# A change to a kernel

A Trainium2 kernel in raw Bass. Each change is traced through the code before it is run; then its result is given, and at the end why.

## The inputs

From the reference program:

~~~python
D_MODEL = 1024
BATCH = 1
SEQ = 512
DEPTH = 1
N_META = 16
HEAD_DIM = 64
FOX_HEADS = 8
FOX_WIDTH = FOX_HEADS * HEAD_DIM
RWKV_HEADS = 8
RWKV_WIDTH = RWKV_HEADS * HEAD_DIM
DECAY_LORA = 64
AAA_LORA = 64
GATE_LORA = 160
ATTN_BLOCK = 128
PEER_HEADS = 8
PEER_QDIM = 256
N_KEYS = 128
N_EXPERTS = N_KEYS * N_KEYS
PEER_TOPK = 16
PEER_CHUNK = 128
NORM_EPS = 1e-6
RWKV_GN_EPS = 64e-5
MASK_VALUE = -1e30
FOX_COLS = 3 * FOX_WIDTH + FOX_HEADS
RWKV_COLS = 3 * RWKV_WIDTH + DECAY_LORA + AAA_LORA + GATE_LORA
GATE_COLS = 2 * D_MODEL
IN_COLS = FOX_COLS + RWKV_COLS + GATE_COLS
kernel_name = 'fox_rwkv7_peer_hybrid_block'
_drawn_inputs = setup_inputs
def setup_inputs(seed: int = 0) -> dict:
    key = jax.random.key(seed)
    ks = iter(jax.random.split(key, 32))
    L = DEPTH
    def nrm(shape, scale):
        return scale * jax.random.normal(next(ks), shape, jnp.float32)
    def uni(shape, lo, hi):
        return jax.random.uniform(next(ks), shape, jnp.float32, lo, hi)
    return {
        'x': nrm((BATCH, SEQ, D_MODEL), 1.0),
        'meta_tokens': nrm((N_META, D_MODEL), 1.0),
        'norm1_g': 1.0 + nrm((L, D_MODEL), 0.02),
        'w_in': nrm((L, D_MODEL, IN_COLS), D_MODEL ** -0.5),
        'fox_q_norm': 1.0 + nrm((L, FOX_HEADS, HEAD_DIM), 0.02),
        'fox_k_norm': 1.0 + nrm((L, FOX_HEADS, HEAD_DIM), 0.02),
        'fox_f_bias': 4.0 + nrm((L, FOX_HEADS), 0.5),
        'rwkv_mu': uni((L, RWKV_COLS), 0.0, 1.0),
        'rwkv_w0': uni((L, RWKV_WIDTH), -6.0, -1.0),
        'rwkv_w_up': nrm((L, DECAY_LORA, RWKV_WIDTH), 0.1),
        'rwkv_a0': nrm((L, RWKV_WIDTH), 0.1),
        'rwkv_a_up': nrm((L, AAA_LORA, RWKV_WIDTH), 0.5 * AAA_LORA ** -0.5),
        'rwkv_g_up': nrm((L, GATE_LORA, RWKV_WIDTH), GATE_LORA ** -0.5),
        'rwkv_k_k': 0.85 + nrm((L, RWKV_WIDTH), 0.05),
        'rwkv_k_a': 1.0 + nrm((L, RWKV_WIDTH), 0.05),
        'rwkv_r_k': nrm((L, RWKV_HEADS, HEAD_DIM), 0.1),
        'rwkv_ln_g': 1.0 + nrm((L, RWKV_WIDTH), 0.02),
        'rwkv_ln_b': nrm((L, RWKV_WIDTH), 0.02),
        'w_branch_fox': nrm((L, FOX_WIDTH, D_MODEL), FOX_WIDTH ** -0.5),
        'w_branch_rwkv': nrm((L, RWKV_WIDTH, D_MODEL), RWKV_WIDTH ** -0.5),
        'w_out': nrm((L, D_MODEL, D_MODEL), D_MODEL ** -0.5),
        'norm2_g': 1.0 + nrm((L, D_MODEL), 0.02),
        'peer_w_q': nrm((L, D_MODEL, PEER_HEADS * PEER_QDIM), D_MODEL ** -0.5),
        'peer_sub_k1': nrm((L, N_KEYS, PEER_QDIM // 2), (PEER_QDIM // 2) ** -0.5),
        'peer_sub_k2': nrm((L, N_KEYS, PEER_QDIM // 2), (PEER_QDIM // 2) ** -0.5),
        'peer_u': nrm((L, N_EXPERTS, D_MODEL), D_MODEL ** -0.5),
        'peer_v': nrm((L, N_EXPERTS, D_MODEL), 0.5),
    }
def setup_inputs(seed=0):
    import zlib
    import numpy as np
    out = dict(_drawn_inputs(seed))
    spreads = {}
    factors = {'fox_q_norm': 5.257, 'fox_k_norm': 5.183, 'rwkv_ln_g': 2.832, 'rwkv_ln_b': 2.907}
    for name, (base, spread) in spreads.items():
        noise = np.random.default_rng([zlib.crc32(name.encode()), seed]).standard_normal(out[name].shape)
        drawn = base * np.exp(spread * noise) if base else spread * noise
        out[name] = __import__('jax').numpy.asarray(drawn.astype(out[name].dtype))
    for name, factor in factors.items():
        out[name] = (out[name] * factor).astype(out[name].dtype)
    return out
~~~

## The kernel

This version passes the check below. Parts that the changes do not touch are left out, as marked.

~~~python
from contextlib import ExitStack
import numpy as np
import concourse.bass as bass
from concourse import mybir
F32 = mybir.dt.float32
F32R = mybir.dt.float32r
BF16 = mybir.dt.bfloat16
U32 = mybir.dt.uint32
ALU = mybir.AluOpType
ACT = mybir.ActivationFunctionType
AX = mybir.AxisListType
P = 128
# ... lines 13 to 16 left out
T = N_META + SEQ
TH = T // 2
HD = 64
NH = 8
W5 = NH * HD
NP4 = W5 // P
NQ = SEQ // P
CONSTS = ("ident", "blockones", "blockmean", "ones")
# ... lines 25 to 44 left out
TOPK = 16
# ... lines 46 to 60 left out
def norm_and_project(nc, d, keep):
    cols, zT = keep["cols"], keep["zT"]
    with ExitStack() as ctx:
        def sb(name, shape, dt=F32):
            return ctx.enter_context(nc.sbuf_tensor(name, shape, dt))
        def sem(name):
            s = ctx.enter_context(nc.semaphore(name))
            keep["spent"].append(s.num)
            return s
# ... lines 70 to 80 left out
        loaded = sem("loaded")
# ... lines 82 to 106 left out
        def _(sp):
            sp.dma_start(cols[:], d["cols"]).then_inc(loaded, 16)
            sp.dma_start(keep["ones"][:], d["ones"]).then_inc(loaded, 16)
# ... lines 110 to 117 left out
            for name in CONSTS:
                if name != "ones":
                    sp.dma_start(keep[name][:], d[name]).then_inc(loaded, 16)
            sp.wait_ge(loaded, 16 * (1 + len(CONSTS)))
        @block.scalar
        def _(act):
# ... lines 124 to 129 left out
            act.wait_ge(loaded, 32)
# ... lines 131 to 163 left out
                split(n, n)
            dve.wait_ge(rooted, 2)
            def x_low(k):
                dve.wait_ge(x_hi, k + 1)
                nc.vector.tensor_tensor(xl[:, k], sq[:, k], xh[:, k].bitcast(F32), ALU.subtract).then_inc(x_lo, 1)
            for k in range(KD):
                nc.vector.scalar_tensor_tensor(out=sq[:, k], in0=hT[:, k], scalar=cols[:, C_G1 + k:C_G1 + k + 1],
                                               in1=rstd[:], op0=ALU.mult, op1=ALU.mult).then_inc(scaled, 1)
                if k >= 1:
                    x_low(k - 1)
            x_low(KD - 1)
            def evac(n, s):
                dve.wait_ge(z_done, n + 1)
                nc.vector.tensor_copy(zT[:, n, TH:T], ps[:, 2 * s + 1, 0:TH]).then_inc(evac_b, 1)
            evac(0, 0)
            split(2, 2)
            evac(1, 1)
            with dve.Fori(3, 39, 3) as n0:
                for s in range(3):
                    split(n0 + s, s)
                    evac(n0 + (s - 1), (s - 1) % 3)
            for n in range(39, NZ):
                split(n, n % 3)
                evac(n - 1, (n - 1) % 3)
            evac(NZ - 1, (NZ - 1) % 3)
        @block.tensor
        def _(pe):
            pe.wait_ge(loaded, 32)
            for k in range(KD):
                pe.wait_ge(squared, k + 1)
                for half in range(2):
                    mm = nc.tensor.matmul(ps_ms[:, half, 0:TH], keep["ones"][:], sq[:, k, half * TH:(half + 1) * TH],
                                          start=(k == 0), stop=(k == KD - 1))
            mm.then_inc(summed, 1)
            def tile(n, s):
                pe.wait_ge(w_lo, n + 1)
                if isn(n, 3):
                    pe.wait_ge(evac_a, n - 2)
                    pe.wait_ge(evac_b, n - 2)
                for k in range(KD):
                    if isinstance(n, int) and n == 0:
                        pe.wait_ge(x_lo, k + 1)
                    for half in range(2):
                        t = slice(half * TH, (half + 1) * TH)
                        mm = matmul3(nc, ps[:, 2 * s + half, 0:TH], (wh[:, s, k], wl[:, s, k]),
                                     (xh[:, k, t], xl[:, k, t]), k == 0, k == KD - 1)
                mm.then_inc(z_done, 1)
            loop(pe, tile)
class Chain:
    def __init__(self, eng, sem, base=0):
        self.eng, self.sem, self.base, self.n = eng, sem, base, 0
    def __call__(self, instruction):
        self.n += 1
        instruction.then_inc(self.sem, 1)
        self.eng.wait_ge(self.sem, self.base + self.n)
def fox_attention(nc, d, keep):
    zT, cols, yfT = keep["zT"], keep["cols"], keep["yfT"]
    UNITS = [(u // NQ, u % NQ) for u in range(2 * NQ)]
    NU = len(UNITS)
    KQ = HD + 2
    NT = 2 * NP4
    TILES = [(n // 2, n % 2) for n in range(NT)]
    keys = [N_META + P * (i + 1) for i in range(NQ)]
    def pieces(a, b):
        return [(a, b)] if b <= 512 or a >= 512 else [(a, 512), (512, b)]
    def wait(eng, sem, value):
        if not isinstance(value, int) or value > 0:
            eng.wait_ge(sem, value)
    def pairs(eng, pair):
        pair(0)
        with eng.Fori(1, NP4 - 1) as it:
            pair(it)
        pair(NP4 - 1)
    def shifts(it):
        return range(NP4) if not isinstance(it, int) or it < NP4 - 1 else range(NSHIFT % NP4)
    with ExitStack() as ctx:
        def sb(name, shape, dt=F32):
            return ctx.enter_context(nc.sbuf_tensor(name, shape, dt))
        def sem(name):
            s = ctx.enter_context(nc.semaphore(name))
# ... lines 244 to 249 stand in the diff
        rqk = sb("rqk", [P, NP4, T])
        qk = sb("qk", [P, NH, 2, T])
        qcur = sb("qcur", [P, 2, T])
        vtok = sb("vtok", [P, NP4, 5, P])
        vcur = sb("vcur", [P, 5, P])
        pr = sb("pr", [P, 2, T])
        ptS = sb("ptS", [P, 2, 5, P])
        nmx = sb("nmx", [P, 2])
        rsum = sb("rsum", [P, 2])
        rinv = sb("rinv", [P, 2])
        diff = sb("diff", [P, NP4, T])
        def rstd(n):
            return (rqk, diff)[n // NP4][:, n % NP4]
        s_ps = ctx.enter_context(nc.psum_tensor("s_ps", [P, 2, 1024], F32))
        pt_ps = ctx.enter_context(nc.psum_tensor("pt_ps", [P, 1024], F32))
# ... lines 265 to 274 stand in the diff
            sp.dma_start(mask[:], d["mask"]).then_inc(loaded, 16)
            sp.wait_ge(rows_made, 2)
            for h in range(NH):
                sp.dma_start(qk[HD:HD + 1, h, 0], cum[h:h + 1]).then_inc(gate_rows, 16)
                sp.dma_start(qk[HD + 1:HD + 2, h, 1], ncum[h:h + 1]).then_inc(gate_rows, 16)
# ... lines 280 to 285 stand in the diff
            def pair(it):
                wait(pool, scores, it * NU)
                nc.gpsimd.tensor_copy(qcur[0:KQ], qk[0:KQ, bass.ds(it * 2, 2), 0]).then_inc(q_copied, 1)
                wait(pool, pv_done, it * NU)
                nc.gpsimd.tensor_copy(vcur[:, 0:4], vtok[:, it, 0:4]).then_inc(v_copied, 1)
                nc.gpsimd.tensor_copy(vcur[0:16, 4], vtok[0:16, it, 4]).then_inc(v_copied, 1)
                wait(pool, shifted, it * NP4)
                for i in shifts(it):
                    z = zT[:, it * NP4 + (ZR + i)]
                    nc.gpsimd.tensor_tensor(diff[:, i, 0:1], keep["eps"][:, 3:4], z[:, 0:1],
                                            ALU.subtract).then_inc(diffed, 1)
                    nc.gpsimd.tensor_tensor(diff[:, i, 1:T], z[:, 0:T - 1], z[:, 1:T], ALU.subtract).then_inc(diffed, 1)
            pairs(pool, pair)
        @block.scalar
        def _(act):
            act.wait_ge(steps, 1)
            link = Chain(act, act_steps)
            link(nc.scalar.activation(fg[:, 1], fg[:, 0], ACT.Abs))
            link(nc.scalar.activation(fg[:, 1], fg[:, 1], ACT.Exp, scale=-1.0))
            link(nc.scalar.activation(fg[:, 2], fg[:, 1], ACT.Ln, bias=1.0))
            def square(n):
                m, j = TILES[n]
                if n >= 2:
                    act.wait_ge(summed, n - 1)
                nc.scalar.activation(sqk[:, n % 2], zT[:, (ZQ, ZK)[j] + m], ACT.Square).then_inc(squares, 1)
            square(0)
            for n, (m, j) in enumerate(TILES):
                if n + 1 < NT:
                    square(n + 1)
                act.wait_ge(summed, n + 1)
                nc.scalar.activation(rstd(n), s_ps[:, n % 2].rearrange("p (a b) -> p a b", a=2)[:, :, 0:TH], ACT.Ln,
                                     bias=keep["eps"][:, 1 - j:2 - j], scale=(1.0, 1.0 / HD)[j]).then_inc(roots, 1)
            for n in range(NT):
                act.wait_ge(roots, NT + n)
                nc.scalar.activation(rstd(n), rstd(n), ACT.Exp, scale=-0.5).then_inc(roots, 1)
            for m in range(NP4):
                act.wait_ge(v_turned, m + 1)
                nc.scalar.copy(vtok[:, m, 0:4], pt_ps[:, 0:512]).then_inc(v_ready, 1)
                nc.scalar.copy(vtok[0:16, m, 4], pt_ps[0:16, 512:640]).then_inc(v_ready, 1)
            def pair(it):
                def exp(u):
                    n, b = keys[UNITS[u][1]], u % 2
                    act.wait_ge(maxed, it * NU + u + 1)
                    wait(act, turned, it * NU + (u - 1))
                    wait(act, normed, it * NU + (u - 1))
                    nc.scalar.activation(pr[:, b, 0:n], s_ps[:, b, 0:n], ACT.Exp, bias=nmx[:, b:b + 1],
                                         scale=1.0, accum_out=rsum[:, b:b + 1]).then_inc(expd, 1)
                def pt_out(u):
                    i, b = UNITS[u][1], u % 2
                    act.wait_ge(turned, it * NU + u + 1)
                    wait(act, pv_done, it * NU + (u - 1))
                    nc.scalar.copy(ptS[:, b, 0:i + 1], pt_ps[:, 0:P * (i + 1)]).then_inc(pt_ready, 1)
                    nc.scalar.copy(ptS[0:16, b, i + 1], pt_ps[0:16, 512:640]).then_inc(pt_ready, 1)
                exp(0)
                for u in range(NU):
                    if u + 1 < NU:
                        exp(u + 1)
                    pt_out(u)
            pairs(act, pair)
        @block.vector
        def _(dve):
            link = Chain(dve, steps)
            link(nc.vector.tensor_scalar(fg[:, 0], zT[0:NH, ZFG], cols[0:NH, C_FB:C_FB + 1], None, ALU.add))
            link(nc.vector.tensor_scalar(fg[:, 3], fg[:, 0], 0.0, None, ALU.min))
            dve.wait_ge(act_steps, 3)
            link(nc.vector.tensor_tensor(fg[:, 3], fg[:, 3], fg[:, 2], ALU.subtract))
            link(nc.vector.memset(fg[:, 2], 0.0))
            link(nc.vector.tensor_tensor_scan(cum, fg[:, 3], fg[:, 2], 0.0, ALU.add, ALU.add))
            nc.vector.tensor_scalar(ncum, cum, -1.0, None, ALU.mult).then_inc(rows_made, 1)
            for n, (m, j) in enumerate(TILES):
                dve.wait_ge(roots, NT + n + 1)
                for e in range(2):
                    r, c0 = slice(e * HD, e * HD + HD), (C_QN, C_KN)[j] + m
                    nc.vector.scalar_tensor_tensor(out=qk[0:HD, 2 * m + e, j], in0=zT[r, (ZQ, ZK)[j] + m],
                                                   scalar=cols[r, c0:c0 + 1], in1=rstd(n)[r], op0=ALU.mult,
                                                   op1=ALU.mult).then_inc(qk_ready, 1)
            prepared = link.n
            def values_out(it):
                dve.wait_ge(pv_done, it * NU + NU)
                nc.vector.tensor_copy(yfT[:, it], pv_ps[:]).then_inc(y_out, 1)
            def pair(it):
                link = Chain(dve, steps, it * NU + prepared)
                def row_max(u):
                    n, b = keys[UNITS[u][1]], u % 2
                    dve.wait_ge(scores, it * NU + u + 1)
                    nc.vector.reduce_max(nmx[:, b:b + 1], s_ps[:, b, 0:n], AX.X, negate=True).then_inc(maxed, 1)
                def norm(u):
                    n, b = keys[UNITS[u][1]], u % 2
                    dve.wait_ge(expd, it * NU + u + 1)
                    link(nc.vector.reciprocal(rinv[:, b:b + 1], rsum[:, b:b + 1]))
                    nc.vector.tensor_scalar(pr[:, b, 0:n], pr[:, b, 0:n], rinv[:, b:b + 1], None,
                                            ALU.mult).then_inc(normed, 1)
                def shift(i):
                    dve.wait_ge(diffed, it * 2 * NP4 + 2 * i + 2)
                    nc.vector.scalar_tensor_tensor(out=zT[:, it * NP4 + (ZR + i)], in0=diff[:, i],
                                                   scalar=cols[:, bass.ds(it * NP4 + (C_MU + i), 1)],
                                                   in1=zT[:, it * NP4 + (ZR + i)], op0=ALU.mult,
                                                   op1=ALU.add).then_inc(shifted, 1)
                row_max(0)
                for u in range(NU):
                    if u + 1 < NU:
                        row_max(u + 1)
                    norm(u)
                    if u % 2 and u // 2 in shifts(it):
                        shift(u // 2)
                    if u == 0 and not (isinstance(it, int) and it == 0):
                        values_out(it - 1)
            pairs(dve, pair)
            values_out(NP4 - 1)
        @block.tensor
        def _(pe):
            for n in range(NT):
                pe.wait_ge(squares, n + 1)
                if n >= 2:
                    pe.wait_ge(roots, n - 1)
                for half in range(2):
                    mm = nc.tensor.matmul(s_ps[:, n % 2, half * 512:half * 512 + TH], keep["blockones"][:],
                                          sqk[:, n % 2, half * TH:half * TH + TH], start=True, stop=True)
                mm.then_inc(summed, 1)
            for m in range(NP4):
                if m >= 1:
                    pe.wait_ge(v_ready, 2 * m)
                for j in range(4):
                    nc.tensor.transpose(pt_ps[:, j * P:j * P + P], zT[:, ZV + m, j * P:j * P + P], keep["ident"][:])
                nc.tensor.transpose(pt_ps[0:16, 512:640], zT[:, ZV + m, 512:T], keep["ident"][:]).then_inc(v_turned, 1)
            def score(it, u):
                (e, i), b = UNITS[u], u % 2
                n, q0 = keys[i], N_META + P * i
                if u == 0:
                    pe.wait_ge(q_copied, it + 1)
                wait(pe, expd, it * NU + (u - 1))
                for x, y in pieces(0, n):
                    x0 = max(x, n - P)
                    kt = qk[0:KQ, it * 2 + e, 1]
# ... lines 420 to 426 stand in the diff
                def turn(u):
                    i, b = UNITS[u][1], u % 2
                    pe.wait_ge(normed, it * NU + u + 1)
                    wait(pe, pt_ready, it * 2 * NU + 2 * u)
                    for j in range(i + 1):
                        nc.tensor.transpose(pt_ps[:, j * P:j * P + P], pr[:, b, j * P:j * P + P], keep["ident"][:])
                    nc.tensor.transpose(pt_ps[0:16, 512:640], pr[:, b, (i + 1) * P:(i + 1) * P + 16],
                                        keep["ident"][:]).then_inc(turned, 1)
                def values(u):
                    (e, i), b = UNITS[u], u % 2
                    out = pv_ps[e * HD:e * HD + HD, i * P:i * P + P]
                    if u == 0:
                        pe.wait_ge(v_copied, it * 2 + 2)
                        wait(pe, y_out, it)
                    pe.wait_ge(pt_ready, it * 2 * NU + 2 * u + 2)
                    for j in range(i + 2):
                        k = P if j <= i else 16
                        mm = nc.tensor.matmul(out, vcur[0:k, j, e * HD:e * HD + HD], ptS[0:k, b, j],
                                              start=(j == 0), stop=(j == i + 1))
                    mm.then_inc(pv_done, 1)
                for u in range(NU):
                    turn(u)
                    if u + 2 < NU:
                        score(it, u + 2)
# ... lines 451 to 457 stand in the diff
            pe.wait_ge(v_ready, 2 * NP4)
            pairs(pe, pair)
def rwkv_inputs(nc, d, keep):
    zT, cols = keep["zT"], keep["cols"]
    L, Lx, kk, ka, bonus, g = (keep[n] for n in ("L", "Lx", "kk", "ka", "bonus", "g"))
    with ExitStack() as ctx:
        def sb(name, shape, dt=F32):
            return ctx.enter_context(nc.sbuf_tensor(name, shape, dt))
        def sem(name):
            return ctx.enter_context(nc.semaphore(name))
        tanh_w = sb("tanh_w", [HD, T])
        wa_up = sb("wa_up", [P, W5])
        g_up = sb("g_up", [P, 2, W5])
        reset = sb("reset", [P, T])
        a = sb("a_rate", [P, 2, T])
        sq = sb("r_sq", [P, 2, T])
        rk = sb("r_rk", [P, 2, T])
        rn = sb("r_rn", [P, NP4, T])
        lora_ps = ctx.enter_context(nc.psum_tensor("lora_ps", [P, 3, 2, 512], F32))
        sum_ps = ctx.enter_context(nc.psum_tensor("sum_ps", [P, 2, 512], F32))
        def squares_bank(m):
            return (sum_ps[:], lora_ps[:, 2])[m % 2][:, :, 0:TH]
        loaded = sem("r_loaded")
        squashed = sem("r_squashed")
        lora_done = sem("r_lora_done")
        lora_out = sem("r_lora_out")
        kk_raw = sem("r_kk_raw")
        squared = sem("r_squared")
        summed = sem("r_summed")
        bounded = sem("r_bounded")
        inverted = sem("r_inverted")
        rk_ready = sem("r_rk_ready")
        rk_summed = sem("r_rk_summed")
        bonus_out = sem("r_bonus_out")
        steps = sem("r_steps")
        block = ctx.enter_context(nc.Block())
        @block.sync
        def _(sp):
            sp.dma_start(wa_up[:], d["wa_up"]).then_inc(loaded, 16)
            sp.dma_start(g_up[:], d["g_up"]).then_inc(loaded, 16)
            sp.dma_start(reset[:], d["reset"]).then_inc(loaded, 16)
        @block.vector
        def _(dve):
            def col(c, m):
                return cols[:, c + m:c + m + 1]
            for m in range(NP4):
                nc.vector.tensor_scalar(kk[:, m], zT[:, ZRK + m], col(C_KK, m), None, ALU.mult).then_inc(kk_raw, 1)
            for m in range(NP4):
                dve.wait_ge(summed, m + 1)
                nc.vector.tensor_scalar(rn[:, m], squares_bank(m), 1e-24, None, ALU.max).then_inc(bounded, 1)
            link = Chain(dve, steps)
            dve.wait_ge(kk_raw, NP4)
            dve.wait_ge(inverted, NP4 + 1)
            link(nc.vector.tensor_tensor(kk[:], kk[:], rn[:], ALU.mult))
            def bonus_of(m):
                dve.wait_ge(rk_summed, m + 1)
                nc.vector.tensor_tensor(bonus[:, m], sum_ps[:, :, 0:TH], zT[:, ZRV + m], ALU.mult).then_inc(bonus_out, 1)
            dve.wait_ge(loaded, 48)
            for m in range(NP4):
                r, k, am = zT[:, ZR + m], zT[:, ZRK + m], a[:, m % 2]
                dve.wait_ge(lora_out, 3 * m + 3)
                link(nc.vector.tensor_scalar(Lx[:, m], L[:, m], -float(np.exp(-0.5)), None, ALU.mult))
                link(nc.vector.tensor_tensor_scan(L[:, m], reset[:], Lx[:, m], 0.0, ALU.mult, ALU.add))
                link(nc.vector.tensor_tensor(Lx[:, m], L[:, m], Lx[:, m], ALU.subtract))
                link(nc.vector.tensor_scalar(ka[:, m], am, 1.0, col(C_KA, m), ALU.subtract, ALU.mult))
                link(nc.vector.scalar_tensor_tensor(out=k, in0=ka[:, m], scalar=1.0, in1=k, op0=ALU.add, op1=ALU.mult))
                link(nc.vector.tensor_tensor(ka[:, m], kk[:, m], am, ALU.mult))
                nc.vector.scalar_tensor_tensor(out=rk[:, m % 2], in0=r, scalar=col(C_RK, m), in1=k, op0=ALU.mult,
                                               op1=ALU.mult).then_inc(rk_ready, 1)
                if m >= 1:
                    bonus_of(m - 1)
            bonus_of(NP4 - 1)
        @block.scalar
        def _(act):
            nc.scalar.activation(tanh_w[:], zT[0:HD, ZWA], ACT.Tanh).then_inc(squashed, 1)
            nc.scalar.activation(zT[:, ZGD], zT[:, ZGD], ACT.Sigmoid).then_inc(squashed, 1)
            nc.scalar.activation(zT[32:64, ZFG], zT[32:64, ZFG], ACT.Sigmoid).then_inc(squashed, 1)
            def square(m):
                act.wait_ge(kk_raw, m + 1)
                if m >= 2:
# ... lines 538 to 556 left out
        def _(pe):
# ... lines 558 to 567 left out
            pe.wait_ge(loaded, 48)
            pe.wait_ge(squashed, 3)
            pe.wait_ge(bounded, NP4)
            def lora(m):
# ... lines 572 to 574 left out
                for half in range(2):
                    t = slice(half * TH, half * TH + TH)
                    nc.tensor.matmul(lora_ps[:, 0, half, 0:TH], wa_up[0:HD, c], tanh_w[:, t], start=True, stop=True)
                    nc.tensor.matmul(lora_ps[:, 1, half, 0:TH], wa_up[HD:P, c], zT[HD:P, ZWA, t], start=True, stop=True)
# ... lines 579 to 590 left out
def rwkv_recurrence(nc, d, keep):
    zT, L, Lx, kk, ka, yT = (keep[n] for n in ("zT", "L", "Lx", "kk", "ka", "yT"))
    NLEV = len(LEVELS)
    R = HD + C
    HP = NP4 // 2
    with ExitStack() as ctx:
        def sb(name, shape, dt=F32):
            return ctx.enter_context(nc.sbuf_tensor(name, shape, dt))
        def sem(name):
            return ctx.enter_context(nc.semaphore(name))
# ... lines 601 to 612 left out
        toks = sb("toks", [P, 2, 3, NP4, HD])
        rhs = sb("rhs", [P, NP4, HD])
        nu = sb("nu", [P, NP4, HD])
        last = sb("last", [P, NP4, NCH])
        ST = sb("ST", [P, NP4, HD])
        ps = ctx.enter_context(nc.psum_tensor("r_ps", [P, 8, 512], F32))
        loaded = sem("k_loaded")
# ... lines 620 to 625 left out
        turned = sem("k_turned")
# ... lines 627 to 638 left out
        y_out = sem("k_y_out")
# ... lines 640 to 666 left out
        def _(sp):
            sp.dma_start(mgram[:], d["mgram"]).then_inc(loaded, 16)
            sp.dma_start(mlev[:], d["mlev"]).then_inc(loaded, 16)
            sp.dma_start(eye8[:], d["eye8"]).then_inc(loaded, 16)
            sp.wait_ge(loaded, 48)
            sp.dma_start(keep["wb_fox"][:], d["w_branch"][:, 0]).then_inc(loaded, 16)
            sp.wait_ge(loaded, 64)
        @block.scalar
        def _(act):
            def scale(c, b):
                t = bass.ds(c * C, C)
                if isn(c, 2):
                    act.wait_ge(scaled, 4 * c - 4)
                    act.wait_ge(turned, 3 * c - 3)
# ... lines 681 to 684 left out
            def prepare(c, b):
                for j, bank in enumerate((6, 7, 0)):
                    act.wait_ge(turned, 3 * c + j + 1)
                    x = ps[0:C, bank].rearrange("c (p e f) -> c p e f", p=NP4, e=2)
                    for e in range(2):
                        nc.scalar.copy(toks[e * HD:e * HD + C, b, j], x[:, :, e]).then_inc(tok_out, 1)
# ... lines 691 to 704 left out
        def _(dve):
            nc.vector.memset(ps[32:64], 0.0).then_inc(started, 1)
            nc.vector.memset(ST[:], 0.0).then_inc(started, 1)
            dve.wait_ge(loaded, 48)
# ... lines 709 to 731 left out
            def level(c, b, lv):
# ... lines 733 to 740 left out
                for g in range(2):
                    dve.wait_ge(grown, n * 2 + g + 1)
                    x0 = kinds(lv)[0]
                    i = inv[0:R, b, x0:2, g * HP:g * HP + HP]
                    nc.vector.tensor_tensor(i, i, ps[0:R, 4 + g, x0 * HP * C:2 * HP * C].rearrange(
                        "p (x a b) -> p x a b", x=2 - x0, a=HP), ALU.add).then_inc(grown_out, 1)
            def recur(c, b, lv):
                if lv == 3:
# ... lines 749 to 753 left out
                    nc.vector.tensor_tensor(ST[:], ST[:], last[:, :, bass.ds(c, 1)].broadcast_to([P, NP4, HD]),
                                            ALU.mult).then_inc(s_out, 1)
                    nc.vector.tensor_copy(yT[:, :, bass.ds(c * C, C)],
                                          ps[:, 7, 0:NP4 * C].rearrange("p (a b) -> p a b", a=NP4)).then_inc(y_out, 1)
# ... lines 758 to 760 left out
        def _(pe):
            pe.wait_ge(loaded, 48)
# ... lines 763 to 765 left out
            def heads(pairs=range(NP4)):
                return [(p, slice(e * HD, e * HD + HD), slice(e * HD, e * HD + C)) for p in pairs for e in range(2)]
            def prepare(c, b):
# ... lines 769 to 786 left out
                if isn(c, 2):
                    pe.wait_ge(rhs_out, c - 1)
                    pe.wait_ge(y_out, c - 1)
                    pe.wait_ge(s_add, c - 1)
                for j, (x, bank) in enumerate(((kt, 6), (bt, 7), (vt, 0))):
# ... lines 792 to 795 left out
                    for p in range(NP4):
                        mm = nc.tensor.transpose(ps[0:C, bank, p * P:p * P + P], x[:, b, p], keep["ident"][:])
                    mm.then_inc(turned, 1)
# ... lines 799 to 819 left out
            def sums(bank, col, width, terms, rows):
                for p in range(NP4):
                    for i in range(len(terms(0, slice(0, HD), slice(0, C)))):
# ... lines 823 to 827 left out
            def recur(c, b, lv):
                if lv == 0:
# ... lines 830 to 834 left out
                    sums(6, 0, HD, lambda p, f, t: [(ar[f, b, p, 0], ST[f, p]), (mk[t, b, p, 0:C], toks[t, b, 2, p])],
                         C).then_inc(rhs_done, 1)
                if lv == 1:
                    pe.wait_ge(rhs_out, c + 1)
                    alone()
                    sums(1, 0, HD, lambda p, f, t: [(inv[t, b, 1, p], rhs[t, p])], C).then_inc(u_done, 1)
                if lv == 2:
                    pe.wait_ge(u_out, c + 1)
                    if isn(c, 1):
                        pe.wait_ge(y_out, c)
                    alone()
                    sums(7, 256, HD, lambda p, f, t: [(toks[t, b, 0, p], toks[t, b, 2, p]), (toks[t, b, 1, p], nu[t, p])],
                         HD).then_inc(s_done, 1)
                    sums(7, 0, C, lambda p, f, t: [(ST[f, p], ar[f, b, p, 1]), (toks[t, b, 2, p], mk[t, b, p, C:2 * C]),
                                                   (nu[t, p], mb[t, b, p, C:2 * C])], HD).then_inc(y_done, 1)
            order(lambda c, b: None, prepare, level, recur, pe)
def rwkv_output(nc, d, keep):
# ... lines 852 to 854 left out
    with ExitStack() as ctx:
        def sb(name, shape, dt=F32):
            return ctx.enter_context(nc.sbuf_tensor(name, shape, dt))
        def sem(name):
            return ctx.enter_context(nc.semaphore(name))
# ... lines 860 to 864 left out
        mean, centred, squared, var, rooted, steps, loaded, gates, branch, gated_done = (sem("o_" + n) for n in (
            "mean", "centred", "squared", "var", "rooted", "steps", "loaded", "gates", "branch", "gated"))
        block = ctx.enter_context(nc.Block())
        @block.sync
        def _(sp):
            sp.dma_start(keep["wb_rwkv"][:], d["w_branch"][:, 1]).then_inc(loaded, 16)
            sp.wait_ge(loaded, 16)
# ... lines 872 to 932 left out
        def sb(name, shape, dt=F32):
            return ctx.enter_context(nc.sbuf_tensor(name, shape, dt))
        def sem(name):
            return ctx.enter_context(nc.semaphore(name))
# ... lines 937 to 994 left out
def second_norm(nc, d, keep):
    cols, acc, x2h, x2l, x2t = (keep[n] for n in ("cols", "acc", "x2h", "x2l", "x2t"))
    with ExitStack() as ctx:
        def sb(name, shape, dt=F32):
            return ctx.enter_context(nc.sbuf_tensor(name, shape, dt))
        def sem(name):
            return ctx.enter_context(nc.semaphore(name))
# ... lines 1002 to 1008 left out
        inverted, scaled, turned, gained, x_hi, x_lo, stored, g2_in, x2t_done = (sem("n_" + n) for n in (
            "inverted", "scaled", "turned", "gained", "x_hi", "x_lo", "stored", "g2_in", "x2t_done"))
# ... lines 1011 to 1026 left out
        def _(act):
            for k in range(KD):
                act.wait_ge(turned, k + 1)
# ... lines 1030 to 1044 left out
        def _(pe):
            pe.wait_ge(scaled, NQ)
            for k in range(KD):
                if k >= NBANK:
                    pe.wait_ge(gained, k - NBANK + 1)
                for i in range(NQ):
                    mm = nc.tensor.transpose(ps[:, k % NBANK, i * P:i * P + P], xn[:, i, k * P:k * P + P], keep["ident"][:])
                mm.then_inc(turned, 1)
# ... lines 1053 to 1105 left out
def peer_retrieval(nc, d, keep):
# ... lines 1107 to 1109 left out
    with ExitStack() as ctx:
        def sb(name, shape, dt=F32):
            return ctx.enter_context(nc.sbuf_tensor("q_" + name, shape, dt))
        def sem(name):
            return ctx.enter_context(nc.semaphore("q_" + name))
# ... lines 1115 to 1135 left out
        shifted = sb("shifted", [P, NQ, TOPK])
# ... lines 1137 to 1142 left out
        s_ps = ctx.enter_context(nc.psum_tensor("qs_ps", [P, 2, 512], F32))
# ... lines 1144 to 1147 left out
        loaded = sem("loaded")
        w_hi, w_lo, q_done, q_out, s_done, s_out, found, shift_done, exp_done, listed, turned, t_out, steps = (
            sem(n) for n in ("w_hi", "w_lo", "q_done", "q_out", "s_done", "s_out", "found", "shift_done",
                             "exp_done", "listed", "turned", "t_out", "steps"))
# ... lines 1152 to 1155 left out
        def _(sp):
            sp.dma_start(subk[:], d["subk"]).then_inc(loaded, 16)
            sp.dma_start(iota[:], d["iota16"]).then_inc(loaded, 16)
            sp.dma_start(keep["iota128"][:], d["iota128"]).then_inc(loaded, 16)
# ... lines 1160 to 1170 left out
        def _(act):
# ... lines 1172 to 1181 left out
            def copy_s(h):
                for b in range(2):
# ... lines 1184 to 1186 left out
                    nc.scalar.copy(s[:, b], s_ps[:, b]).then_inc(s_out, 1)
# ... lines 1188 to 1194 left out
            for h in range(PH):
                for j in range(UPH):
# ... lines 1197 to 1204 left out
                    if j == UPH - 1:
                        act.wait_ge(shift_done, h + 1)
                        nc.scalar.activation(gates[:], shifted[:], ACT.Exp).then_inc(exp_done, 1)
# ... lines 1208 to 1214 left out
            act.wait_ge(turned, 3)
            for j, bank in enumerate((q_ps[:, 0], q_ps[:, 1], s_ps[:, 0])):
# ... lines 1217 to 1227 left out
        def _(dve):
# ... lines 1229 to 1247 left out
            for h in range(PH):
# ... lines 1249 to 1286 left out
                nc.vector.tensor_tensor(shifted[:], ctop[:], ctop[:, :, 0:1].broadcast_to([P, NQ, TOPK]),
# ... lines 1288 to 1324 left out
        def _(pe):
# ... lines 1326 to 1332 left out
            def score(h):
                for b in range(2):
# ... lines 1335 to 1337 left out
                    for i in range(NQ):
                        mm = nc.tensor.matmul(s_ps[:, b, i * NK:i * NK + NK], qT[:, b, i * P:i * P + P], subk[:, b],
                                              start=True, stop=True)
                    mm.then_inc(s_done, 1)
            pe.wait_ge(loaded, 48)
# ... lines 1343 to 1356 left out
            for j, bank in enumerate((q_ps[:, 0], q_ps[:, 1], s_ps[:, 0])):
                for i in range(ND):
                    mm = nc.tensor.transpose(bank[:, i * P:i * P + P],
                                             picks[:, j, i].rearrange("p h k -> p (h k)"), keep["ident"][:])
                mm.then_inc(turned, 1)
# ... lines 1362 to 1372 left out
        def sb(name, shape, dt=F32):
            return ctx.enter_context(nc.sbuf_tensor("g_" + name, shape, dt))
        def sem(name):
            return ctx.enter_context(nc.semaphore("g_" + name))
# ... lines 1377 to 1470 left out
        def sb(name, shape, dt=F32):
            return ctx.enter_context(nc.sbuf_tensor(name, shape, dt))
        def sem(name):
            return ctx.enter_context(nc.semaphore(name))
# ... lines 1475 to 1585 left out
def build(nc, d):
    with ExitStack() as ctx:
        def sb(name, shape, dt=F32):
            return ctx.enter_context(nc.sbuf_tensor(name, shape, dt))
        keep = {"spent": []}
# ... lines 1591 to 1595 left out
        EPS_COLS = [EPS, HD * EPS, GN_EPS, 0.0]
# ... lines 1597 to 1656 left out
def layout(x, meta_tokens, norm1_g, w_in, fox_q_norm, fox_k_norm, fox_f_bias,
# ... lines 1658 to 1679 left out
    d["ident"] = np.eye(P, dtype=np.float32)
    d["blockones"] = np.kron(np.eye(2), np.ones((HD, HD))).astype(np.float32)
    d["ones"] = np.ones((P, P), np.float32)
    d["mask"] = np.where(np.tril(np.ones((P, P), bool)), 0.0, MASKED).astype(np.float32)
# ... lines 1684 to 1686 left out
    d["blockmean"] = d["blockones"] / HD
# ... lines 1688 to 1690 left out
    def both_parities(m):
        o = np.zeros((P,) + m.shape[1:], np.float32)
        o[0:C], o[HD:HD + C] = m, m
# ... lines 1694 to 1721 left out
~~~

## The check

Each version is built for the chip and then run in the instruction-level simulator with its race detector on. The run must end, and the outputs must be finite and agree with the reference within bounds. A version can fail by a data race, a semaphore race, a deadlock, NaN or inf, wrong values, a read of memory that it has not written, or a refusal by the build. The simulator fills memory that was never written with NaN and refuses most reads of bytes that still belong to an earlier tile.

## Change 1, to the kernel above

~~~diff
--- before.py
+++ after.py
@@ -244,6 +244,8 @@
             keep["spent"].append(s.num)
             return s
         mask = sb("mask", [P, P])
+        mask_b = sb("mask_b", [P, P], BF16)
+        ident_b = sb("ident_b", [P, P], BF16)
         fg = sb("fg", [NH, 6, T])
         cum, ncum = fg[:, 4], fg[:, 5]
         sqk = sb("sqk", [P, 2, T])
@@ -265,10 +267,10 @@
         pv_ps = ctx.enter_context(nc.psum_tensor("pv_ps", [P, 512], F32))
         (loaded, steps, act_steps, rows_made, gate_rows, squares, summed,
          roots, qk_ready, v_turned, v_ready, q_copied, v_copied, scores, maxed, expd, normed, turned, pt_ready,
-         pv_done, y_out, diffed, shifted) = (sem("f_" + n) for n in (
+         pv_done, y_out, diffed, shifted, mask_made) = (sem("f_" + n) for n in (
              "loaded", "steps", "act_steps", "rows_made",
              "gate_rows", "squares", "summed", "roots", "qk_ready", "v_turned", "v_ready", "q_copied", "v_copied",
-             "scores", "maxed", "expd", "normed", "turned", "pt_ready", "pv_done", "y_out", "diffed", "shifted"))
+             "scores", "maxed", "expd", "normed", "turned", "pt_ready", "pv_done", "y_out", "diffed", "shifted", "mask_made"))
         block = ctx.enter_context(nc.Block())
         @block.sync
         def _(sp):
@@ -280,6 +282,9 @@
         @block.gpsimd
         def _(pool):
             nc.gpsimd.memset(qk[HD:KQ], 1.0).then_inc(rows_made, 1)
+            nc.gpsimd.tensor_copy(ident_b[:], keep["ident"][:]).then_inc(mask_made, 1)
+            pool.wait_ge(loaded, 16)
+            nc.gpsimd.tensor_copy(mask_b[:], mask[:]).then_inc(mask_made, 1)
             pool.wait_ge(gate_rows, 32 * NH)
             pool.wait_ge(qk_ready, 2 * NT)
             pool.wait_ge(v_ready, 2 * NP4)
@@ -420,7 +425,7 @@
                     if x < x0:
                         nc.tensor.matmul(s_ps[:, b, x:x0], qcur[0:KQ, e, q0:q0 + P], kt[:, x:x0], start=True, stop=True)
                     nc.tensor.matmul(s_ps[:, b, x0:y], qcur[0:KQ, e, q0:q0 + P], kt[:, x0:y], start=True, stop=False)
-                    mm = nc.tensor.matmul(s_ps[:, b, x0:y], keep["ident"][:], mask[:, x0 - (n - P):y - (n - P)],
+                    mm = nc.tensor.matmul(s_ps[:, b, x0:y], ident_b[:], mask_b[:, x0 - (n - P):y - (n - P)],
                                           start=False, stop=True)
                 mm.then_inc(scores, 1)
             def pair(it):
@@ -451,7 +456,7 @@
                     elif not (isinstance(it, int) and it == NP4 - 1):
                         score(it + 1, u + 2 - NU)
                     values(u)
-            pe.wait_ge(loaded, 16)
+            pe.wait_ge(mask_made, 2)
             pe.wait_ge(roots, NT)
             score(0, 0)
             score(0, 1)
~~~

### Trace

1. The diff, hunk by hunk.
- Hunk 1: two new SBUF tensors, `mask_b` and `ident_b`, each [128, 128] bf16.
- Hunk 2: one new semaphore, `mask_made`, through `sem`, which also appends it to `keep["spent"]`.
- Hunk 3: on GpSimd, after the `qk` memset, a copy `keep["ident"]` to `ident_b` (+1 on `mask_made`), `pool.wait_ge(loaded, 16)`, a copy `mask` to `mask_b` (+1 on `mask_made`).
- Hunk 4: in `score`, the second matmul of the group on `s_ps[:, b, x0:y]` takes `ident_b` and `mask_b` instead of the fp32 pair.
- Hunk 5: on TensorE, `pe.wait_ge(loaded, 16)` becomes `pe.wait_ge(mask_made, 2)`.

2. Space and names. Each new tensor holds 128 × 2 = 256 bytes a partition, 512 bytes together; the growth is small and the allocations of `keep` are left out, so no total is formed. The name tuple gains `mask_made` in last place on both sides, 24 names against 24 strings. The code that consumes `keep["spent"]` is left out. The Trainium skill ("Trainium Kernel Development and Optimization") gives 256 semaphores a core; this adds one.

3. Is `keep["ident"]` written before GpSimd reads it? No wait stands in front of the copy inside this block. The writer is in `norm_and_project`: `sp.dma_start(keep[name][:], d[name]).then_inc(loaded, 16)` for each name of `CONSTS` other than `ones`. With `cols` and `ones` that is five printed DMAs, 80 in all, and `sp.wait_ge(loaded, 16 * (1 + len(CONSTS)))` is 16 × 5 = 80. The sync engine therefore ends that block only after `ident` has landed. What carries that order to GpSimd in the next block is the boundary between the two `nc.Block()` scopes and whatever `build` places there, and those lines are left out. The GpSimd stream already depends on that boundary for its first instruction: the memset of `qk[HD:KQ]` writes freshly allocated SBUF with no wait, after the earlier phase freed its tensors. The first writes to `ident_b` and `mask_b` come later in that same stream. The closing line on the writer's side is the wait for 80.

4. Is `mask` landed before its copy? The only printed increment of this phase's `loaded` is `sp.dma_start(mask[:], d["mask"]).then_inc(loaded, 16)`. The row DMAs go to `gate_rows`. One DMA, one full count of 16, and `pool.wait_ge(loaded, 16)` stands directly before the read. After the change `mask` has no other printed reader, so dropping TensorE's wait on `loaded` leaves no access uncovered.

5. Can `mask_made >= 2` be met by anything less than both copies? Two instructions increment it, each by 1, each attached to the copy itself. The value reaches 2 only when both have completed, whichever finishes first. Nothing else increments it, and the wait is outside every loop. All reads of `ident_b` and `mask_b` are in `score`, first called as `score(0, 0)` two lines after the wait. Neither tensor is written again, so no later write can overtake a read.

6. Neighbours on GpSimd. The memset writes `qk` partitions 64 and 65, the first copy writes `ident_b`, the second `mask_b`. No instruction reads what its predecessor wrote, so the lack of a barrier between the eight cores touches nothing here. All operands are in SBUF, start at partition 0, and span whole tensors, which is legal for an engine without PSUM access.

7. Does the new wait close a cycle? Sync issues the mask DMA first, before `sp.wait_ge(rows_made, 2)`. GpSimd issues its memset (+1 on `rows_made`) before `pool.wait_ge(loaded, 16)`, and the DMA waits on nothing. TensorE reaches `mask_made >= 2` after its sums and the `v_turned` transposes; both increments precede GpSimd's waits on `gate_rows`, `qk_ready` and `v_ready`. `score(0, 0)` then waits for `q_copied >= 1`, which follows those three waits: `gate_rows` reaches 16 × 2 × 8 = 256 = `32 * NH`, and `v_ready` reaches 8 from transposes issued before TensorE's new wait. Every wait can be met.

8. Shapes of the changed matmul, with `keys` = 144, 272, 400, 528.
- i = 0: piece (0, 144), `x0` = 16, output columns 16:144, `mask_b[:, 0:128]`.
- i = 1: `x0` = 144, columns 144:272; i = 2: `x0` = 272, columns 272:400; both take `mask_b[:, 0:128]`.
- i = 3: pieces (0, 512) and (512, 528), n − P = 400. First: `x0` = 400, columns 400:512, `mask_b[:, 0:112]`. Second: `x0` = 512, columns 512:528, `mask_b[:, 112:128]`.
All slices lie inside [128, 128]. The offset 112 × 2 = 224 bytes is a multiple of the element size. Both operands are bf16 with K = 128, and the output is fp32 PSUM inside one bank.

9. Accumulation across two dtypes. The fp32 matmul with `start=True` clears the bits of its bank and sets them on columns `x0:y`, all four quadrants (M = 128). The bf16 matmul with `start=False` writes the same columns directly afterwards. The Trainium skill ("PSUM — Partial Sum Buffer") states that a matmul without the first flag adds wherever the bit is set, and, under engine versus sequencer instructions, that matmuls start and complete in program order. The bits belong to the PSUM columns, so the add happens onto the fp32 scores. The earlier block `x:x0` loses its bits but keeps its data, and nothing accumulates there. The increment `mm.then_inc(scores, 1)` stays on the last matmul, so the counts `it * NU + u + 1` (1, ..., 8 for `it` = 0, up to 32 for `it` = 3) are untouched.

10. Does bf16 change the values? `ident` holds 0 and 1, exact in bf16. Allowed positions of `mask` hold 0.0, also exact, so their scores gain sums of zeros. The definition of `MASKED` is left out. bf16 keeps the exponent range of fp32: a value such as the reference's −1e30 rounds by under half a percent and stays finite, and 0 × that value is zero. Each masked output element receives exactly one product 1 × `MASKED`. The row maximum comes from an allowed column, since the 16 meta columns are never masked, and `Exp` of the masked entries stays at or near zero. A rounding of under half a percent in a large negative offset does not reach the probabilities.

11. Could the build refuse it? A bf16 matmul is an ordinary form with fp32 accumulation in PSUM. On a builder check against an fp32 and a bf16 matmul within one start-to-stop group, or against a casting `tensor_copy` on GpSimd, the Trainium skill does not say; the printed lines give no ground for a refusal, and this remains the main residual doubt.

12. Weighing. No fault was found. The riskiest new access is TensorE's read of `mask_b`, at the end of a chain from DMA through GpSimd; `pool.wait_ge(loaded, 16)` and `pe.wait_ge(mask_made, 2)` close it. Next is the read of `keep["ident"]`, whose load completes under the wait for 80 in the earlier block. The lesser risks are a build refusal over dtypes or space. The version is expected to pass.

Verdict before the run: it passes the check (chance of passing: 89 in 100).

### Result

The version failed with a data race.

~~~text
RaceCondition: Serialization hazard (Pool instruction with Q7 core 0 writing SBUF partitions 64-79 then Pool instruction with Q7 core 4 writing SBUF partitions 64-79): the earlier instruction is Pool instruction #9 and engine Pool is only synchronized with Pool instructions through #8 when the current instruction issues; two Q7 cores both reading, or both writing, the same 16 SBUF partitions at the same time can corrupt data and hang the Pool engine (seen on trn2 hardware). Make the Pool engine wait for the earlier instruction's completion before it issues the current one.
Earlier instruction:
I-948 :  PL Memset out=[dt.float32@qk_set+540672:[[8448, 2], [1, 8448]]] mode=Const constant=1065353216  update:S[f_rows_made]++1
Current instruction:
I-949 :  PL TensorCopy out=[dt.bfloat16@ident_b_set:[[128, 128], [1, 128]]] in=[dt.float32@ident_set:[[128, 128], [1, 128]]]  update:S[f_mask_made]++1
~~~

## Trying a fix

The message puts Pool instruction #9, the memset of `qk[HD:KQ]`, against the copy into `ident_b`, with Pool synchronized only through #8. The memset offset 540672 is 64 × 8448 and its count is 2, so the operand starts at partition 64. Cores are counted from there, so core 0 serves 64-79. The copy starts at partition 0 over 128 partitions, so core 4 serves 64-79. Disjoint tensors do not help, contrary to step 6. Change 1 put the copy directly behind the memset; the old successor came after `gate_rows`, which follows `rows_made` on sync. A repair needs a wait for the memset. `rows_made >= 1` could be met by the `ncum` increment alone; 2 counts both. Swapping the order keeps the hazard. The other printed Pool instructions start at partition 0.

~~~diff
--- before.py
+++ after.py
@@ -283,4 +283,5 @@
         def _(pool):
             nc.gpsimd.memset(qk[HD:KQ], 1.0).then_inc(rows_made, 1)
+            pool.wait_ge(rows_made, 2)
             nc.gpsimd.tensor_copy(ident_b[:], keep["ident"][:]).then_inc(mask_made, 1)
             pool.wait_ge(loaded, 16)
~~~

`rows_made` has two printed increments, the memset and `ncum`, so 2 proves that the memset completed before either copy issues. The new risk is a cycle, but `ncum` needs only `steps` and `act_steps`, neither of which needs Pool, and TensorE increments `v_turned` before waiting for `mask_made`. Both copies use the same core for each partition. No space or semaphore is added. The remaining doubt is a hidden fault in the mixed fp32 and bf16 accumulation, which looks small. Chance of passing: 92 in 100.

The patched version passed the check.

The run confirms that waiting for `rows_made` to reach 2 before the first copy removes the race; the patched version was not run on a chip. The wait is real ordering and keeps the whole change. It orders more than needed: both copies now also wait for VectorE's `ncum`, which neither reads. A semaphore of the memset's own would order the memset alone. The printed lines show no other place to mend.

## Why change 1 failed

The deciding rule comes from the message: two Q7 cores must not both write, or both read, the same 16 SBUF partitions at once, and here it holds across different tensors. Before the change the memset was followed by `pool.wait_ge(gate_rows, 32 * NH)`, and those row DMAs issue only after `sp.wait_ge(rows_made, 2)`, which needs the memset complete.

The message says that the hazard was seen on trn2.

The trace in hindsight. Step 6 visited the right pair and cleared it: "No instruction reads what its predecessor wrote, so the lack of a barrier between the eight cores touches nothing here." It tested only read after write and assumed that writes to different tensors cannot conflict. Its next claim, that all operands "start at partition 0, and span whole tensors", is false on both counts for the memset, which the same step had placed at partitions 64 and 65. That differing start, beside a 128-partition copy, was the sign in the printed code.

The step also did not ask what had ordered the memset before the change: every later GpSimd instruction stood behind the `gate_rows` wait, and the two copies were inserted ahead of it. Step 12's "No fault was found" falls with step 6. Of the steps that bear on the patched version, 5 and 7 hold: the two copies alone bring `mask_made` to 2, and the waits of change 1 close no cycle; the wait that the patch adds was checked in the section on the fix.

To carry over. Check also whether the insertion lands ahead of a wait that used to order the earlier instruction.
